# A change to a kernel

A Trainium2 kernel in raw Bass. Each change is traced through the code before it is run; then its result is given, and at the end why.

## The inputs

From the reference program:

~~~python
D_MODEL = 1024
BATCH = 1
SEQ = 256
DEPTH = 2
N_MEM = 256
N_MIXERS = 2
D_MIX = D_MODEL
XA_HEADS = 4
XA_HEAD_DIM = D_MODEL // 16
D_XA = XA_HEADS * XA_HEAD_DIM
D_TOK = D_MIX - D_XA
CONV_WIDTH = 3
ML_HEADS = 4
ML_HEAD_DIM = D_TOK // ML_HEADS
ML_CHUNK = 64
QK_CONV_WIDTH = 4
D_FF = 256 * int(math.ceil(8 * D_MODEL / 3 / 256))
LN_EPS = 1e-5
DEEPNORM_ALPHA = (2.0 * DEPTH) ** 0.25
DEEPNORM_BETA = (8.0 * DEPTH) ** -0.25
N_CONV_LAYERS = (DEPTH + 1) // 2
N_MLSTM_LAYERS = DEPTH // 2
D_IN_CONV = 3 * D_TOK + D_XA
D_IN_MLSTM = 4 * D_TOK + 2 * ML_HEADS + D_XA
DEPTH_2 = 1
CHUNK = 64
MAX_STREAM_CHUNKS = 64
POOL_WINDOWS = (2, 4, 8, 16)
POOL_GROUPS = len(POOL_WINDOWS)
D_POOL = D_MODEL // 2
POOL_GW = D_POOL // POOL_GROUPS
D_CONV = D_MODEL // 2
CONV_WIDTH_2 = 31
N_HEADS = 8
QK_NOPE = 64
QK_ROPE = 32
V_HEAD = 64
Q_LORA = 384
KV_LORA = 256
ROPE_THETA = 10000.0
Q_BLOCK = 128
N_BRANCH = 3
OFF_CONV = D_POOL
OFF_Q = OFF_CONV + 2 * D_CONV
N_EXPERTS = 16
def setup_inputs(seed=0):
    out = dict(first_inputs(seed))
    for name, value in second_inputs(seed + 1).items():
        if name != "x":
            out[name + "_2"] = value
    return out
def setup_inputs(seed=0):
    import zlib
    import numpy as np
    out = dict(_drawn_inputs(seed))
    spreads = {}
    factors = {'head_norm_g': 4.162,
     'b_gate_2': 2.727,
     'conv_b_2': 3.393,
     'conv_ln_g_2': 3.398,
     'conv_ln_b_2': 8.0,
     'q_norm_g_2': 8.0,
     'kv_norm_g_2': 4.369,
     'ln2_b_2': 2.796,
     'pool_scale_2': 5.841}
    for name, (base, spread) in spreads.items():
        noise = np.random.default_rng([zlib.crc32(name.encode()), seed]).standard_normal(out[name].shape)
        drawn = base * np.exp(spread * noise) if base else spread * noise
        out[name] = jnp.asarray(drawn.astype(out[name].dtype))
    for name, factor in factors.items():
        out[name] = (out[name] * factor).astype(out[name].dtype)
    return out
~~~

## The kernel

This version passes the check below. Parts that the changes do not touch are left out, as marked.

~~~python
import collections
import math
from contextlib import ExitStack
import numpy as np
import concourse.bass as bass
from concourse import mybir
from concourse.alu_op_type import AluOpType as ALU
D = 1024
T = 256
FF = 2816
NEXP = 16
NG = 4
# ... lines 13 to 17 left out
TILE = 2048
PI = math.pi
MIX_ORDER = (6, 0, 2, 4)
def weight_tiles():
    tiles = []
    def ffn(gate, up, down, gi, ui, di, chunks, up0, late=None):
        for c in range(chunks):
            tiles.append((gate, gi(c), 0, 8, *up0(0, c)))
            tiles.append((up, ui(c), 0, 8, *up0(1, c)))
            if c:
                tiles.append((down, di(c - 1), *late(c - 1), 0, D))
        tiles.append((down, di(chunks - 1), *late(chunks - 1), 0, D))
# ... lines 30 to 36 left out
    def mixed(l):
        for k in MIX_ORDER:
            tiles.append(("w_out", (l,), k, k + 2, 0, D))
# ... lines 40 to 72 left out
    tiles.append(("w_ukv_2", (0,), 0, 2, 0, D))
# ... lines 74 to 86 left out
    rows("w_out_2", (0,), 8, 0, D)
    tiles.append(("ple_proj_2", (0,), 0, 2, 0, D))
# ... lines 89 to 103 left out
AR = 10500
FIXED = 4
RANKED = NEXP - FIXED
HALVES = [[(0, 64, q), (64, 128, q + 1)] for q in (0, 2, 5, 7, 9)]
PIECES = HALVES + [[(32 * i, 32 * i + 32, 4) for i in range(3)] + [(96, 128, 11)], [(32 * i, 32 * i + 32, 12 + i) for i in range(4)]]
# ... lines 109 to 116 stand in the diff
def job_columns(n):
    return sorted({q for _, _, q in PIECES[n]})
def group_jobs(G):
    return range(2 * G - 1, 2 * G + 1) if G else range(1)
def group_of(n):
# ... lines 122 to 124 left out
GROUPS = JOBS // 2 + 1
# ... lines 126 to 132 left out
def expert_tiles(gated):
    order = []
    def parts(n, *js):
        if n < JOBS:
            order.extend((n, q, j) for j in js for q in job_columns(n))
# ... lines 138 to 142 left out
    for n in range(2, JOBS + 1):
# ... lines 144 to 149 left out
class Signal:
    def __init__(self, sem, step=1):
        self.sem, self.step, self.value, self.after, self.dry = sem, step, 0, {}, True
    def up(self, *events):
        self.value += self.step
        for event in events:
            self.after[event] = self.value
        return self.sem, self.step
    def at(self, *event):
        return self.sem, self.after.get(event, self.step) if self.dry else self.after[event]
    def now(self):
        return self.sem, max(self.value, self.step)
    def mark(self, *event):
        self.after[event] = self.value
    def knows(self, *event):
        return event in self.after
Pass = collections.namedtuple("Pass", "pe act dve whi_made wlo_made")
class Need:
    def __init__(self, e):
        self.e, self.met = e, {}
    def wait_ge(self, sem, value):
        if self.met.get(id(sem), 0) < value:
            self.e.wait_ge(sem, value)
            self.met[id(sem)] = value
# ... lines 174 to 218 left out
    def __init__(self, ar, at=0):
        self.ar, self.at = ar, at
# ... lines 221 to 224 left out
def program(nc, A, out):
# ... lines 226 to 229 left out
    with ctx:
        def sb(name, shape, dt=f32):
            return ctx.enter_context(nc.sbuf_tensor(name, shape, dt))
        def sem(name):
            return ctx.enter_context(nc.semaphore(name))
        raw = [sb(f"raw{i}", [128, TILE]) for i in range(NR)]
        ring_at = -(-nc.sbuf_base // 32) * 32
        whi = [sb(f"whi{i}", [128, TILE], f32r) for i in range(NS)]
        wlo = [sb(f"wlo{i}", [128, TILE], f32r) for i in range(NS)]
        hold = [nc.alloc_sbuf_tensor_at(f"hold{i}", [128, TILE], f32, offset=ring_at + 4 * TILE * i) for i in range(2 * NS)]
        x = sb("x", [128, 2, D])
        r = sb("r", [128, 2, D])
        xs_at = -(-nc.sbuf_base // 32) * 32
        xs = sb("xs", [128, 2, 8, T], f32r)
        xe = nc.alloc_sbuf_tensor_at("xe", [128, 2, 8, T], f32, offset=xs_at)
        xhi, xlo = xs[:, 0, :, :], xs[:, 1, :, :]
# ... lines 246 to 253 stand in the diff
        kT = sb("kT", [128, 2, 2, T])
        vm = sb("vm", [128, 2, 2, T])
        rsum = sb("rsum", [128, 2, 2])
        nmu = sb("nmu", [128, 2])
        dev = sb("dev", [128, 2])
        ve = sb("ve", [128, 2])
        rstd = sb("rstd", [128, 2])
# ... lines 261 to 268 left out
        def P(name, a=0, b=None):
            lo, hi = POFF[name]
            return par[:, lo + a:(hi if b is None else lo + b)]
        ident = P("ident")
        gbv = gb[:, :, :].rearrange("p a d -> p (a d)")
        pe, act, dve, pool = [Signal(sem(n)) for n in ("s_pe", "s_act", "s_dve", "s_pool")]
        whi_made, wlo_made = Signal(sem("s_whi")), Signal(sem("s_wlo"))
        pe2, act2, dve2 = [Signal(sem(n)) for n in ("o_pe", "o_act", "o_dve")]
        whi_made2, wlo_made2 = Signal(sem("o_whi")), Signal(sem("o_wlo"))
        main = Pass(pe, act, dve, whi_made, wlo_made)
# ... lines 279 to 292 stand in the diff
        for t in tiles:
            offs.append(offs[-1] + 128 * tile_width(t))
        main_tiles = len(tiles)
        slot = [i % NR for i in range(main_tiles)]
        prior = [i - NR if i >= NR else None for i in range(main_tiles)]
        out2_0 = next(i for i, t in enumerate(tiles) if t[0] == "w_out_2")
        etiles = [expert_tiles(v == 0) for v in range(PASSES)]
        enumber = [{t: i for i, t in enumerate(tiles_)} for tiles_ in etiles]
        esequence = [(v, i) for v in range(PASSES) for i in range(len(etiles[v]))]
        eplace = {vi: g for g, vi in enumerate(esequence)}
        ring = [g for g in range(len(esequence)) if g not in ONCE]
        turn_of = {g: k for k, g in enumerate(ring)}
        def i_slot(v, i):
            g = eplace[v, i]
            return WSLOTS + ONCE.index(g) if g in ONCE else turn_of[g] % WSLOTS
        place = {}
        def emptied(key):
            for s in (act, dve, act2, dve2):
# ... lines 311 to 322 left out
        class Memory:
            def __init__(self, arena, qT, pbuf):
                self.qT, self.pbuf = qT, pbuf.rearrange("p (h t n) -> p h t n", h=4, t=2)
                self.pT = [arena.take(2 * T).rearrange("p (m n) -> p m n", m=2) for _ in range(2)]
# ... lines 327 to 330 left out
        cz = [arena.take(2 * 258).rearrange("p (b n) -> p b n", b=2) for _ in range(2)]
        cacc = [arena.take(2 * T).rearrange("p (b n) -> p b n", b=2) for _ in range(2)]
# ... lines 333 to 344 left out
        zp = [arena.take(2 * 259).rearrange("p (b n) -> p b n", b=2) for _ in range(2)]
        qk = [[arena.take(2 * T).rearrange("p (b n) -> p b n", b=2) for _ in range(2)], [hf[:, s, :, :] for s in range(2)]]
        sc = [arena.take(384) for _ in range(2)]
        m1 = Memory(arena, qT1, gbv)
# ... lines 349 to 356 left out
        gin = ar[:, 0:2 * D]
# ... lines 358 to 383 left out
        G2 = [gb[:, s, 512 * h:512 * h + 512] for s in range(2) for h in range(2)]
# ... lines 385 to 392 left out
        sq = zc[:, :, 0:256]
        pTr = kT[:, 0, :, :]
        pp = blocks(ar[:, 0:2 * D], D)
        def held(i):
            return [hold[h * NS + i % NS][:, :] for h in range(2)]
        m4 = main_tiles - 4
        wslots = [ar[:, 2 * D + TILE * i:2 * D + TILE * (i + 1)] for i in range(3)]
        wslots += [raw[(m4 + i) % NR][:, :] for i in range(2)] + held(m4) + [raw[(m4 + 2 + i) % NR][:, :] for i in range(2)]
        wslots += held(m4 + 1) + held(m4 + 2) + held(m4 + 3)
# ... lines 402 to 408 stand in the diff
        earlier = arena.take(128)
        allone = arena.take(128)
        slot_i = arena.take(130).bitcast(i32)
        slot_row = arena.take(128)
        slot_col = arena.take(3)
# ... lines 414 to 437 left out
        wsl = arena.take(JOBS)
        xT7 = xe[:, 1, :, :]
        xes = [xe[:, 0, :, :], blocks(r[:, :, :].rearrange("p t d -> p (t d)"), T)]
# ... lines 441 to 458 left out
        def tensor(e):
# ... lines 460 to 466 left out
            class Tile:
                def __init__(self, name, n0=None, made=wlo_made):
                    self.i = i = st["tile"]
                    t = tiles[i]
                    assert t[0] == name and (n0 is None or t[4] == n0), (t, name, n0)
# ... lines 472 to 476 left out
                def used(self):
# ... lines 478 to 487 left out
            def x_rows(n, t=None):
                def wait(k):
# ... lines 490 to 492 left out
                    for t_ in range(2) if t is None else [t]:
                        need.wait_ge(*dve.at("xT", n, k // 4, t_))
                return wait
            def cols(o, w, c0, m, hi, lo, wait):
                for k in range(w.kb):
                    w.wait(k)
                    wait(k)
                    wh, wl = w.hi[:, k, c0:c0 + m], w.lo[:, k, c0:c0 + m]
# ... lines 501 to 504 left out
            def pair(key, w, hi, lo, wait, m=128):
# ... lines 506 to 508 left out
                ins.then_inc(*pe.up(("bank", key), w.used()))
            def parted(key, w, wait):
                for j in range(2):
# ... lines 512 to 521 left out
                    ins.then_inc(*pe.up(("bank", (*key, j)), *([w.used()] if j else [])))
            def parted_early(key, w, wait):
# ... lines 524 to 535 left out
                for j in range(2):
                    ins[j].then_inc(*pe.up(("bank", (*key, j)), *([w.used()] if j else [])))
            def rows_of(w, t, hi, lo, k0, mine, start, stop, wait, done=(), amid=()):
                for i, outs in enumerate([[o] for o in mine] if stop else [mine]):
                    for k in range(w.kb):
# ... lines 541 to 547 left out
                        for o, c0, c1 in outs:
                            mm(o, lh, w.hi[:, k, c0:c1], st_, False)
                        for o, c0, c1 in outs:
                            mm(o, lh, w.lo[:, k, c0:c1], False, False)
                        for o, c0, c1 in outs:
                            ins = mm(o, ll, w.hi[:, k, c0:c1], False, en)
                    if i < len(done):
                        ins.then_inc(*pe.up(*done[i]))
            def big_rows(tag, name, ntile, hi, lo, wait, splits=((0, 512), (512, 1024)), n0=None, hook={}, tail=False, amid=(), first_amid=(),
                         opened=None, turns={}):
                y = opened["y"] if opened else [claim(4 + j, "y", tag, j) for j in range(2)]
                outs = [[(y[i][:, 0:c1 - c0], c0, c1) for i, (c0, c1) in enumerate(splits)], None]
                for group in row_groups(ntile, tail, opened):
                    begun = opened and group[0] == 0
                    ws = opened["w"] if begun else [Tile(name, n0) for _ in group]
                    for t in range(1 if begun else 0, 2):
                        if (group[0], t) in turns:
                            turns[group[0], t]()
                        if outs[t] is None:
                            y = [claim(6 + j, "y", tag, 2 + j) for j in range(2)]
                            outs[t] = [(y[i][:, 0:c1 - c0], c0, c1) for i, (c0, c1) in enumerate(splits)]
                        for j, w in zip(group, ws):
                            stop = j == ntile - 1
                            done = [[("y", tag, t, i)] for i in range(2)] if stop else [[]]
                            done[-1] += [w.used()] if t else []
                            rows_of(w, t, hi, lo, w.k0, outs[t], j == 0, stop, lambda k, j=j: wait(j, k), done if stop or t else (),
# ... lines 574 to 579 left out
            def open_half(f, ws, t, wait, amid=()):
                b = bank("open", f, t)
                for i, w in enumerate(ws):
                    done = ([("bank", ("open", f, t))] if i else []) + ([w.used()] if t else [])
                    rows_of(w, t, xhi, xlo, 0, [(b[:, 256 * i:256 * i + 256], 0, 256)], True, True, wait, [done] if done else (),
# ... lines 585 to 593 left out
            def ffn(f, n, opened=None):
# ... lines 595 to 598 left out
                def down(w, t, c, done=()):
                    s = c % 2
                    rows_of(w, t, hhi[:, s, :, :], hlo[:, s, :, :], 0, outs(t), c == 0, c == CHUNKS - 1,
                            lambda k: need.wait_ge(*dve.at("hlo", f, c)), done)
                for c in range(CHUNKS):
# ... lines 604 to 612 left out
                    if 0 < c < CHUNKS - 1:
# ... lines 614 to 616 left out
                        down(w, 1, d, [[("down", f, d), w.used()]])
                    pend.append(c)
                ws = [Tile("ffn_w_down"), Tile("ffn_w_down")]
                for t in range(2):
                    down(ws[0], t, pend[0], [[ws[0].used()]] if t else ())
                    down(ws[1], t, pend[1], [[("y", ("ffn", f), t, 0)], [("y", ("ffn", f), t, 1)] + ([ws[1].used()] if t else [])])
# ... lines 623 to 638 left out
            def memory_values(l, amid):
                w, b = Tile("w_kv_mem", 256), bank("values", l)
                for t in range(2):
                    rows_of(w, t, mhi, mlo, 0, [(b[:, 256 * t:256 * t + 256], 0, 256)], True, True, mem_ready(l),
                            [[("bank", ("values", l)), w.used()]] if t else (), amid if t else ())
# ... lines 644 to 679 left out
            def mlstm_mixer():
                w, b = Tile("w_gates", 0), bank("gates")
                ins = cols(b[0:36, 0:256], w, 0, 36, xhi, xlo, x_rows(4))
                ins.then_inc(*pe.up(("bank", ("gates",)), w.used()))
# ... lines 684 to 767 left out
            for j, w in enumerate(latents["w"]):
                rows_of(w, 0, xhi, xlo, w.k0, [(latents["y"][i][:, 0:c1 - c0], c0, c1) for i, (c0, c1) in enumerate(latent)], j == 0, False,
# ... lines 770 to 788 left out
            for j in range(2):
                w = Tile("w_in_2", 0)
                for t in range(2):
                    done = ([("bank", ("pool", t))] if j else []) + ([w.used()] if t else [])
                    rows_of(w, t, xhi, xlo, w.k0, [(rows_p[t][:, :], 0, 512)], j == 0, j == 1, x_rows(6), [done] if done else ())
            def pool_means():
                for i in range(2):
                    b = bank("pooled", i)
                    need.wait_ge(*act.at("up", 1))
                    need.wait_ge(*means_in.at("means"))
# ... lines 799 to 812 left out
            for i, wdt in ((0, 512), (1, 256)):
                w = Tile("w_uq_2", 512 * i)
                for t in range(2):
                    rows_of(w, t, mhi[:, 4:7, :], mlo[:, 4:7, :], 0, [(y[2 * t + i][:, 0:wdt], 0, wdt)], True, True,
                            lambda k: need.wait_ge(*dve.at("latT", 1, 1)), [[("uq", i), w.used()]] if t else ())
# ... lines 818 to 821 left out
            for t in range(2):
                rows_of(w, t, hhi[:, 0, :, :], hlo[:, 0, :, :], 0, [(y[2 * t + i][:, :], 512 * i, 512 * i + 512) for i in range(2)], True, True,
                        lambda k: need.wait_ge(*dve.at("latT", 1, 1)), [[("y", "ukv", t, 0)], [("y", "ukv", t, 1)] + ([w.used()] if t else [])])
            gate = {"n": 0}
            def gate_half():
# ... lines 827 to 832 left out
                ins.then_inc(*pe.up(("bank", ("gate", n, j, f)), *([w.used()] if f else [])))
            def project(name, hi, lo, wait, banks):
                for j in range(2):
# ... lines 836 to 839 left out
                    ins.then_inc(*pe.up(("projected", name, j), w.used()))
# ... lines 841 to 846 left out
            def turn_qk(h):
# ... lines 848 to 850 left out
                for n, src in enumerate((qf, kf)):
                    for t in range(2):
                        ins = tr(b[0:96, 256 * n + 128 * t:256 * n + 128 * t + 128], src[:, t, h, :], 128)
# ... lines 854 to 899 left out
            need.wait_ge(*act.at("sq"))
            for t in range(2):
                for k in range(4):
                    ins = mm(b[:, t:t + 1], sq[:, k, 128 * t:128 * t + 128], ones[:, 0:1], k == 0, k == 3)
            ins.then_inc(*pe.up(("bank", ("var",))))
            gate_half()
            b = bank("rstd")
            need.wait_ge(*dve.at("dg"))
            mm(b[:, 0:256], ones, dg, True, True).then_inc(*pe.up(("bank", ("rstd",))))
# ... lines 909 to 914 left out
            def affinities(t):
# ... lines 916 to 918 left out
                need.wait_ge(*router_in.at("router"))
# ... lines 920 to 924 left out
            def gate_part(c, t, at=None, step=None):
# ... lines 926 to 929 left out
                need.wait_ge(*slot_in[i_slot(0, i)].at("we", 0, i))
                w = blocks(wslots[i_slot(0, i)], T)
# ... lines 932 to 935 left out
                if t:
                    ins.then_inc(*pe.up(("bank", ("pleg", c)), ("used", 0, "gate", c)))
            turned(7, 0)
            w = Tile("ple_proj_2")
            def embedded(t, n):
                b = bank("ple", t, n)
                rows_of(w, t, hhi[:, 0, :, :], hlo[:, 0, :, :], 0, [(b[:, :], 512 * n, 512 * n + 512)], True, True,
                        lambda k: need.wait_ge(*dve.at("pT")), [[("bank", ("ple", t, n))] + ([w.used()] if t and n else [])])
# ... lines 944 to 967 left out
            def experts(v, s):
                def job(n):
                    return JOBS * v + n
                def weights_in(n, q, j, width=D):
                    i = enumber[v][n, q, j]
                    need.wait_ge(*slot_in[i_slot(v, i)].at("we", v, i))
                    return blocks(wslots[i_slot(v, i)], width)
                def gather(G):
# ... lines 976 to 979 left out
                    for q in range(4):
                        b = bank("gather", v, G, q)
                        for k in range(2):
                            c = 128 * (2 * q + k)
                            for z, src in enumerate((tok_hi, tok_lo)):
                                for t in range(2):
                                    ins = mm(b[:, 256 * k:256 * k + w_], src[:, t, c:c + 128], gsel[:, t, 0:w_], z == 0 and t == 0,
# ... lines 987 to 997 left out
                def up(n, j):
                    if j == 0:
                        claim(4 + 2 * (n % 2), "egate", v, n)
                        claim(5 + 2 * (n % 2), "eup", v, n)
                    out = [place["egate", v, n], place["eup", v, n]]
                    c0 = group_at(n)
                    ws = [(p0, p1, weights_in(n, q, j)) for p0, p1, q in PIECES[n]]
                    need.wait_ge(*s.act.at("gx", v, group_of(n), j))
                    for k in (2 * j, 2 * j + 1):
                        for z in range(2):
                            for p0, p1, w in ws:
                                ins = mm(out[z][p0:p1, :], xes[group_of(n) % 2][:, k, c0 + p0:c0 + p1], w[:, k % 2, 512 * z:512 * z + 512], k == 0, k == 7)
                    ins.then_inc(*s.pe.up(("used", v, n, j), *([("up", v, n)] if j == 3 else [])))
# ... lines 1011 to 1019 left out
                    need.wait_ge(*(s.dve.at("posvT", v) if v else dve.at("empty", ("placesT",))))
                    for p0, p1, q in PIECES[n]:
                        ins = mm(b[p0:p1, 0:256], sel16[:, q, 0:p1 - p0], posvT if v else posT, True, True)
                    ins.then_inc(*s.pe.up(("bank", ("pbc", v, n))))
                def down(n, i):
                    b, j = bank("ey", v, n, i), 4 + i
# ... lines 1026 to 1034 stand in the diff
                def scatter(n, i):
                    need.wait_ge(*s.dve.at("T", v, n))
                    need.wait_ge(*s.dve.at("ysplit", v, n, i))
                    for t in range(2):
                        b = bank("back", v, n, i, t)
                        mm(b[:, :], tsel[:, n % 2, 128 * t:128 * t + 128], y_hi[:, 512 * i:512 * i + 512], True, False)
# ... lines 1041 to 1076 left out
                for n in range(2, JOBS + 1):
                    if n < JOBS:
                        up(n, 0)
                    turn_h(n - 1)
                    if n < JOBS:
                        up(n, 1)
                    if n % 2 == 0 and n + 1 < JOBS:
# ... lines 1084 to 1086 left out
                    for i in range(2):
                        down(n - 1, i)
                        if n == JOBS:
                            scatter_last(n - 1, i)
                    if n == JOBS:
# ... lines 1092 to 1103 left out
            with e.If_ne(reg, 0):
                for s in (pe, act, dve, pool, *raw_in, *slot_in):
# ... lines 1106 to 1108 left out
                pe2.mark("end")
                for s in (pe2, act2, dve2):
                    need.wait_ge(*s.at("end"))
        def scalar(e):
# ... lines 1113 to 1117 left out
            def round_tile(i):
                t = tiles[i]
                made = whi_made
                if i >= NS:
                    need.wait_ge(*pe.at("tile", i - NS))
                for n in range(len(part_cuts(t)) - 1):
                    c0, c1 = part_cols(i, n)
                    if i == 0:
                        need.wait_ge(*xT_in[n].at("xT"))
                        copy(xhi[:, 2 * n:2 * n + 2, :], xTr[:, 2 * n:2 * n + 2, :]).then_inc(*act.up(("xhi", 0, n)))
                    need.wait_ge(*(piece_in[i][n] if i < 2 else raw_in[slot[i]]).at("raw", i))
                    copy(whi[i % NS][:, c0:c1], raw_t[slot[i]][:, c0:c1]).then_inc(*made.up((i, n)))
            w = Stream(round_tile, main_tiles)
# ... lines 1131 to 1183 left out
            def load_gb(n, k):
                e.dma_start(gbv, A["ln"][k:k + 1, :].broadcast_to((128, 2 * D))).then_inc(*gb_in.up(("gb", n)))
# ... lines 1186 to 1188 left out
            def square(n, t):
                need.wait_ge(*act.now())
                need.wait_ge(*dve.at("nmu", n, t))
                e.activation(hfl, r[:, t, :], ACT.Square, bias=nmu[:, t:t + 1],
                             accum_out=dev[:, t:t + 1]).then_inc(*act.up(("sq", n, t)))
            def mem_round(l):
                need.wait_ge(*mem_in.at("memT", l))
# ... lines 1196 to 1314 left out
            ffn(0, between={3: lambda: load_gb(0, 0), 4: rotary, 6: lambda: mem_round(0)})
# ... lines 1316 to 1321 left out
            load_gb(1, 1)
# ... lines 1323 to 1329 left out
            load_gb(2, 2)
# ... lines 1331 to 1337 left out
            load_gb(3, 3)
# ... lines 1339 to 1344 left out
            e.dma_start(hn, A["rows"][:, 24:792].broadcast_to((128, 768))).then_inc(*hn_in.up(("hn",)))
            mlstm_mixer()
            need.wait_ge(*dve.at("mix", 1, 0))
            load_gb(4, 4)
# ... lines 1349 to 1354 left out
            load_gb(5, 5)
# ... lines 1356 to 1358 left out
            e.dma_start(gin, A["ln"][6:7, :].broadcast_to((128, 2 * D))).then_inc(*gbin_in.up(("gin",)))
            e.dma_start(means, A["means"][:, :].rearrange("p (g n) -> p g n", g=4)).then_inc(*means_in.up(("means",)))
# ... lines 1361 to 1435 left out
            for _ in range(2):
# ... lines 1437 to 1442 left out
            def scores(h):
                need.wait_ge(*dve.at("mx_s", h))
                for t, (c0, c1) in enumerate(halves):
                    ins = e.activation(S[h % 3][:, c0:c1], S[h % 3][:, c0:c1], ACT.Exp, bias=mx_s[:, 2 * h + t:2 * h + t + 1],
# ... lines 1447 to 1458 left out
            need.wait_ge(*dve.at("centred"))
            e.activation(sq, ca, ACT.Square).then_inc(*act.up(("sq",)))
# ... lines 1461 to 1480 left out
            e.dma_start(pTr, blocks(A["pT"][:, :], T)).then_inc(*p_in.up(("pT",)))
# ... lines 1482 to 1487 left out
            load_gb(6, 7)
            need.wait_ge(*p_in.at("pT"))
# ... lines 1490 to 1508 left out
            turned(7, 1)
            embedded(1, 0)
            tokens(1)
            need.wait_ge(*pe.at("bank", ("router",)))
            e.activation(aff, blocks(place["router",][:, 0:32], 16), ACT.Sigmoid).then_inc(*act.up(("aff",), took(("router",))))
# ... lines 1514 to 1520 stand in the diff
                    for q in range(4):
                        need.wait_ge(*s.pe.at("bank", ("gather", v, G, q)))
                        if G > 1:
                            need.wait_ge(*s.pe.at("up", v, 2 * G - 4))
                        copy(xes[G % 2][:, 2 * q:2 * q + 2, 0:w_],
# ... lines 1526 to 1531 left out
                def turn_h(n):
                    need.wait_ge(*s.pe.at("bank", ("hT", v, n)))
                    if n > 1:
                        need.wait_ge(*s.pe.at("bank", ("ey", v, n - 2, 1)))
                    copy(hTb[:, n % 2, :, :], blocks(place["hT", v, n][:, :], 128)).then_inc(*s.act.up(took(("hT", v, n)), ("hT", v, n)))
                def take(n, i):
# ... lines 1538 to 1543 stand in the diff
                        gate_part(c)
                gather(0)
                silu(0)
                gather(1)
                turn_h(0)
                for i in range(2):
                    take(0, i)
                silu(1)
                for n in range(2, JOBS + 1):
                    turn_h(n - 1)
                    if n == 2 and s is main:
                        load_flag()
                    if n % 2 == 0 and n + 1 < JOBS:
# ... lines 1557 to 1561 left out
                    if n < JOBS:
# ... lines 1563 to 1576 left out
            with e.Else():
                for s in (pe, act, dve, pool, *raw_in, *slot_in):
# ... lines 1579 to 1581 left out
                act2.mark("end")
                for s in (pe2, act2, dve2):
                    need.wait_ge(*s.at("end"))
                last_norm()
        def vector(e):
# ... lines 1587 to 1589 left out
            def rest_tile(i):
                hi_made, made = whi_made, wlo_made
                if i >= NS:
                    need.wait_ge(*pe.at("tile", i - NS))
                for n in range(len(part_cuts(tiles[i])) - 1):
                    c0, c1 = part_cols(i, n)
# ... lines 1596 to 1599 left out
                    e.tensor_tensor(wlo[i % NS][:, c0:c1], raw_t[slot[i]][:, c0:c1], whi[i % NS][:, c0:c1].bitcast(f32),
                                    ALU.subtract).then_inc(*made.up((i, n)))
            w = Stream(rest_tile, main_tiles)
            def rest(lo, src, hi, event, scale=None):
                need.wait_ge(*act.at(*event))
                if scale is None:
                    return e.tensor_tensor(lo, src, hi.bitcast(f32), ALU.subtract)
                return e.scalar_tensor_tensor(out=lo, in0=src, scalar=scale, in1=hi.bitcast(f32), op0=ALU.mult, op1=ALU.subtract)
# ... lines 1608 to 1636 left out
                        then(e.tensor_tensor(corr[j], corr[j], place["up", f, c, j][:, 0:256], ALU.add), took(("up", f, c, j)))
# ... lines 1638 to 1656 left out
            def mean(n, t):
                need.wait_ge(*dve.at("r", n, t, 1))
                e.tensor_scalar(nmu[:, t:t + 1], rsum[:, t, 0:1], rsum[:, t, 1:2], -1.0 / D, ALU.add,
# ... lines 1660 to 1664 left out
            def centre(n, t, gbt, loaded):
                need.wait_ge(*loaded)
                need.wait_ge(*dve.at("nmu", n, t))
                e.scalar_tensor_tensor(out=x[:, t, :], in0=r[:, t, :], scalar=nmu[:, t:t + 1], in1=gbt[:, 0:D], op0=ALU.add,
                                       op1=ALU.mult).then_inc(*dve.up(("centred", n, t)))
            def variance(n, t):
                eps = 4 * LN_EPS if n in TWICE else LN_EPS
                need.wait_ge(*act.at("sq", n, t))
                e.tensor_scalar(ve[:, t:t + 1], dev[:, t:t + 1], 1.0 / D, eps, ALU.mult, ALU.add).then_inc(*dve.up(("ve", n, t)))
            def scaled(n, t, gbt, dst=x):
                need.wait_ge(*dve.at("centred", n, t))
                need.wait_ge(*pool.at("rstd", n, t))
                for h in range(2):
                    sums_too = {} if dst is x else {"accum_out": rsum[:, t, h:h + 1]}
                    e.scalar_tensor_tensor(out=half_of(dst, t, h), in0=half_of(x, t, h), scalar=rstd[:, t:t + 1],
                                           in1=gbt[:, D + 512 * h:D + 512 * h + 512], op0=ALU.mult, op1=ALU.add,
# ... lines 1681 to 1686 left out
            def layer_norm(n, tag, half, loaded, fill=(), opening=False):
                sums(n, 0, tag, half)
                centre(n, 0, gbv, loaded)
                variance(n, 0)
                scaled(n, 0, gbv)
# ... lines 1692 to 1699 left out
                centre(n, 1, gbv, loaded)
# ... lines 1701 to 1703 left out
                if opening:
# ... lines 1705 to 1708 left out
                    scaled(n, 1, gbv)
                    turned(n, 1)
                    w.ahead(1)
                else:
                    scaled(n, 1, gbv)
# ... lines 1714 to 1720 left out
            def rotary():
                ang, kk, rr, ab = [cw[:, i, :, :] for i in range(4)]
                need.wait_ge(*pos_in.at("pos"))
                then(e.tensor_copy(posf, posi[:, :]))
                need.wait_ge(*par_in.at("par"))
# ... lines 1726 to 1734 left out
                src = ang
                for c in (C1, C2, C3):
                    then(e.scalar_tensor_tensor(out=rr, in0=kk, scalar=-c, in1=src, op0=ALU.mult, op1=ALU.add))
                    src = rr
# ... lines 1739 to 1791 left out
            def mlstm_mixer():
# ... lines 1793 to 1855 left out
                need.wait_ge(*hn_in.at("hn"))
# ... lines 1857 to 1868 left out
            need.wait_ge(*x_in.at("x"))
            layer_norm(1, ("ffn", 0), True, gb_in.at("gb", 0), [lambda: w.tile(1), lambda: w.tile(1)])
            conv_mixer()
            w.rows(4, tail=True)
            layer_norm(2, "out0", False, gb_in.at("gb", 1), opening=True)
            ffn(1, True, {6: lambda: mem_rest(1)})
            layer_norm(3, ("ffn", 1), True, gb_in.at("gb", 2), [lambda: w.tile(1)], opening=True)
            ffn(2, True)
            layer_norm(4, ("ffn", 2), True, gb_in.at("gb", 3), [lambda: w.tile(1)])
            mlstm_mixer()
            w.rows(4, {0: mlstm_turned}, tail=True)
            layer_norm(5, "out1", False, gb_in.at("gb", 4), opening=True)
# ... lines 1881 to 1999 left out
            def scores(h):
# ... lines 2001 to 2005 left out
                for t, (c0, c1) in enumerate(halves):
                    ins = e.tensor_reduce(mx_s[:, 2 * h + t:2 * h + t + 1], S[i][:, c0:c1], X, ALU.max, negate=True)
# ... lines 2008 to 2024 left out
            e.tensor_tensor(ca, ca, place["mean",][:, 0:256].unsqueeze(1).to_broadcast([128, 4, 256]),
                            ALU.subtract).then_inc(*dve.up(("centred",), took(("mean",))))
# ... lines 2027 to 2038 left out
            need.wait_ge(*pe.at("bank", ("rstd",)))
            need.wait_ge(*dve.at("centred"))
            e.tensor_tensor(ca, ca, place["rstd",][:, 0:256].unsqueeze(1).to_broadcast([128, 4, 256]),
                            ALU.mult).then_inc(*dve.up(("normed",), took(("rstd",))))
# ... lines 2043 to 2062 left out
            layer_norm(7, "out2", False, gb_in.at("gb", 6), [lambda: w.tile(1)])
# ... lines 2064 to 2066 left out
            def first_max(oh, src, n, *events):
                m_ = small[:, 0:2]
                dd = desc[:, :, 0:n]
                then(e.tensor_reduce(m_, src, X, ALU.max))
                then(e.tensor_tensor(oh, src, m_.unsqueeze(2).to_broadcast([128, 2, n]), ALU.is_equal))
# ... lines 2072 to 2075 left out
            def route():
                need.wait_ge(*act.at("aff"))
                need.wait_ge(*brow_in.at("brow"))
# ... lines 2079 to 2137 left out
            def experts(v, s, part=range(JOBS + 1), amid=None):
# ... lines 2139 to 2153 left out
                if part is None:
# ... lines 2155 to 2173 left out
                def take(n, i):
                    need.wait_ge(*s.act.at("yhi", v, n, i))
                    c0, c1 = 512 * i, 512 * i + 512
                    e.tensor_tensor(y_lo[:, c0:c1], place["ey", v, n, i][:, :], y_hi[:, c0:c1].bitcast(f32),
                                    ALU.subtract).then_inc(*s.dve.up(("ysplit", v, n, i), took(("ey", v, n, i))))
                def add(n, i):
                    if n == JOBS - 1 and v in (0, PASSES - 1):
                        return
                    for t in range(2):
                        need.wait_ge(*s.pe.at("back", v, n, i, t))
                        xa = half_of(x, t, i)
                        if n or v > 1:
                            need.wait_ge(*s.dve.at("added", t, *((v, n - 1) if n else (v - 1, JOBS - 1)), i))
                        elif v:
# ... lines 2188 to 2215 left out
                if 0 in part:
                    if v:
                        for t in range(2):
                            need.wait_ge(*dve.at("columns"))
                            if v > 1:
                                need.wait_ge(*s.pe.at("picked", v - 1, GROUPS - 1))
                                need.wait_ge(*s.pe.at("bank", ("pbc", v - 1, JOBS - 1)))
# ... lines 2223 to 2228 left out
                    if s is main:
# ... lines 2230 to 2241 left out
                for n in part:
                    if n < 2:
                        continue
                    if n == 2 and s is main:
                        load_flag()
                    if n % 2 == 0 and n + 1 < JOBS:
                        weights(group_of(n + 1))
                        if n + 3 < JOBS:
                            pick(group_of(n + 3))
                    columns(n - 1)
                    for i in range(2):
                        take(n - 1, i)
                        if i == 0 and n == JOBS and amid:
# ... lines 2255 to 2259 left out
                    if n < JOBS:
# ... lines 2261 to 2272 left out
            def last_add(t, h, s=dve):
                y = place["back", 0, JOBS - 1, h, t]
                need.wait_ge(*pe.at("back", 0, JOBS - 1, h, t))
# ... lines 2276 to 2278 left out
            def first_halves(s=dve):
                for t in range(2):
                    last_add(t, 0, s)
            def last_norm():
                for t in range(2):
                    last_add(t, 1)
                    mean(8, t)
                for t in range(2):
                    centre(8, t, gbv, gb_in.at("gb", 7))
                    variance(8, t)
                for t in range(2):
                    scaled(8, t, gbv)
            experts(0, main, range(JOBS))
            met, value = dict(need.met), dve.value
            with e.If_ne(reg, 0):
                experts(0, main, (JOBS,), first_halves)
                dve.mark("end")
                for s in (pe, act, dve, pool, *raw_in, *slot_in):
                    need.wait_ge(*s.at("end"))
                for t in range(2):
                    for n in range(2):
                        xa = half_of(x, t, n)
                        e.tensor_tensor(xa, xa, place["back", 0, JOBS - 1, n, t][:, :],
                                        ALU.add).then_inc(*dve2.up(("added", t), took(("back", 0, JOBS - 1, n, t))))
                for v in range(1, PASSES):
                    experts(v, over)
                dve2.mark("end")
                for s in (pe2, act2, dve2):
                    need.wait_ge(*s.at("end"))
                first_halves(dve2)
                need.wait_ge(*dve2.now())
                last_norm()
            need.met, dve.value = met, value
            with e.Else():
                experts(0, main, (JOBS,), first_halves)
                last_norm()
        def gpsimd(e):
# ... lines 2316 to 2319 left out
            def rstd_of(n, t):
                need.wait_ge(*dve.at("ve", n, t))
                e.tensor_tensor(rstd[:, t:t + 1], ve[:, t:t + 1], mhalf[:, 0:1], ALU.pow).then_inc(*pool.up(("rstd", n, t)))
# ... lines 2323 to 2410 left out
            with e.If_ne(reg, 0):
                for s in (pe2, act2, dve2):
# ... lines 2413 to 2415 left out
        def sync(e):
            need = Need(e)
            def load(i, c0=0, c1=None, landed=None):
                w = tile_width(tiles[i])
                src = A["ws"][offs[i]:offs[i] + 128 * w].rearrange("(p c) -> p c", c=w)
                c1 = w if c1 is None else c1
                if prior[i] is not None:
# ... lines 2423 to 2441 stand in the diff
                elif wslot_after[turn_of[g]] is None:
                    need.wait_ge(*pe.at("bank", ("rstd",)))
                elif wslot_after[turn_of[g]][0] == "raw":
                    i_ = wslot_after[turn_of[g]][1]
                    need.wait_ge(*wlo_made.at(i_, len(part_cuts(tiles[i_])) - 2))
                else:
                    need.wait_ge(*pe.at(*wslot_after[turn_of[g]]))
                if n == "gate":
                    src = A["wg"][128 * j:128 * j + 128, :]
                elif q < FIXED:
                    row = EROWS * (RANKED + q) + 128 * j
                    src = A["we"][row:row + 128, :]
                elif isinstance(e, Counting):
                    src = A["we"][0:128, :]
                else:
                    if j == 0:
                        need.wait_ge(*dve.at("rows"))
# ... lines 2459 to 2465 stand in the diff
                e.dma_start(xTr[:, 2 * n:2 * n + 2, :], blocks(A["xT"][:, :], T)[:, 2 * n:2 * n + 2, :]).then_inc(*xT_in[n].up(("xT",)))
                load(0, *part_cols(0, n), piece_in[0][n])
            for n in range(4):
                load(1, *part_cols(1, n), piece_in[1][n])
            for i in range(2, NR):
                load(i)
            for i in range(NR, main_tiles):
                if i == 6:
                    e.dma_start(par[:, :], A["par"][:, :]).then_inc(*par_in.up(("par",)))
                    e.dma_start(posi[:, :], A["pos"][:, :]).then_inc(*pos_in.up(("pos",)))
                if i == 10:
                    e.dma_start(memT, blocks(A["memT"][:, :], T)).then_inc(*mem_in.up(("memT", 0)))
                if i == 14:
                    e.dma_start(x[:, :, :], A["x"][0].rearrange("(t p) d -> p t d", p=128)).then_inc(*x_in.up(("x",)))
                    e.dma_start(brow[:, :], A["rows"][:, 0:24].broadcast_to((128, 24))).then_inc(*brow_in.up(("brow",)))
                if i == again:
# ... lines 2482 to 2484 left out
                        need.wait_ge(*dve.at("xT", 2, 1, t))
                    e.dma_start(memT, blocks(A["memT"][:, :], T)).then_inc(*mem_in.up(("memT", 1)))
                load(i)
                if i == out2_0:
                    for n in range(4):
# ... lines 2490 to 2499 stand in the diff
            reg = e.alloc_register("flag_sp")
            e.reg_load(reg, flag[0:1, 1:2].bitcast(i32))
            met = dict(need.met)
            with e.If_ne(reg, 0):
                for s in (pe, act, dve, pool, *raw_in, *slot_in):
                    need.wait_ge(*s.at("end"))
                for v in range(1, PASSES):
                    for i in range(len(etiles[v])):
                        load_expert(v, i)
                for s in (pe2, act2, dve2):
# ... lines 2510 to 2512 left out
            for t in range(2):
                for h in range(2):
                    need.wait_ge(*dve.at("x", 8, t, h))
                    e.dma_start(half_of(ov, t, h), half_of(x, t, h)).then_inc(*out_in.up(("out", t, h)))
            need.wait_ge(*out_in.at("out", 1, 1))
        for engine in (tensor, scalar, vector, gpsimd, sync):
            engine(Counting())
        for s in every:
            s.value, s.dry = 0, False
        with nc.Block() as block:
            @block.sync
            def _(e):
                sync(e)
            @block.scalar
            def _(e):
                scalar(e)
            @block.vector
            def _(e):
                vector(e)
            @block.gpsimd
            def _(e):
                gpsimd(e)
            @block.tensor
            def _(e):
# ... lines 2537 to 2545 left out
def lay_out(inputs):
# ... lines 2547 to 2558 left out
    up = a["exp_w_up_2"][0].reshape(NEXP, 4, 2, 128, D).transpose(0, 1, 3, 2, 4).reshape(NEXP, 4, 128, 2 * D)
    down = a["exp_w_down_2"][0].reshape(NEXP, 4, 128, 2, 512).transpose(0, 3, 2, 1, 4).reshape(NEXP, 2, 128, 2 * D)
    we = np.concatenate([up, down], axis=1).reshape(NEXP * EROWS, 2 * D)
# ... lines 2562 to 2586 left out
    ln = np.stack([np.concatenate([p, q]) for p, q in zip(g, b)])
# ... lines 2588 to 2594 left out
    wg = a["ple_gate_2"][0].reshape(8, 128, GATES, T).transpose(2, 1, 0, 3).reshape(GATES * 128, 2 * D)
    wr = a["w_router_2"].reshape(8, 128, NEXP).transpose(1, 0, 2).reshape(128, -1)
    return {"ws": ws, "we": we, "wg": wg, "wr": wr, "par": par, "means": np.ascontiguousarray(means), "ln": ln, "rows": np.ascontiguousarray(rows), "x": a["x"], "xT": token_major_T(a["x"][0]),
            "memT": token_major_T(a["mem"][0]), "pT": token_major_T(a["p_2"][0, 0]), "pos": a["positions_2"].reshape(2, 128).T}
def kernel(**inputs):
# ... lines 2600 to 2607 left out
    out = nc.dram_tensor("out_0", (1, T, D), mybir.dt.float32, kind="ExternalOutput").ap()
# ... lines 2609 to 2611 left out
~~~

## The check

Each version is built for the chip and then run in the instruction-level simulator with its race detector on. The run must end, and the outputs must be finite and agree with the reference within bounds. A version can fail by a data race, a semaphore race, a deadlock, NaN or inf, wrong values, a read of memory that it has not written, or a refusal by the build. The simulator fills memory that was never written with NaN and refuses most reads of bytes that still belong to an earlier tile.

## Change 1, to the kernel above

~~~diff
--- before.py
+++ after.py
@@ -109,8 +109,8 @@
 ROOM = 4 * [64] + [96] + 6 * [64] + 5 * [32]
 JOBS, PASSES = len(PIECES), 4
 WSLOTS = 15
-LATE = 3 * 512
-ONCE = (0, 8)
+LATE = (2 * 512, 3 * 512, 4 * 512)
+ONCE = (0, 8, 12, 17)
 EROWS = 768
 def halved(v, n, j):
     return (v, n, j) == (0, JOBS - 1, 5)
@@ -246,8 +246,10 @@
         mhi = sb("mhi", [128, 8, T], f32r)
         mlo = sb("mlo", [128, 8, T], f32r)
         hf = sb("hf", [128, 2, 2, T])
+        hs_at = -(-nc.sbuf_base // 32) * 32
         hhi = sb("hhi", [128, 2, 2, T], f32r)
         hlo = sb("hlo", [128, 2, 2, T], f32r)
+        hs = nc.alloc_sbuf_tensor_at("hs", [128, TILE], f32, offset=hs_at)
         gb = sb("gb", [128, 2, D])
         par = sb("par", [128, NPAR])
         brow = sb("brow", [128, 24])
@@ -279,14 +281,14 @@
         over = Pass(pe2, act2, dve2, whi_made2, wlo_made2)
         raw_in = [Signal(sem(f"s_raw{i}"), 16) for i in range(NR)]
         slot_in = [Signal(sem(f"s_slot{i}"), 16) for i in range(WSLOTS + len(ONCE))]
-        late_in = [Signal(sem(f"s_late{i}"), 16) for i in range(4)]
+        late_in = [[Signal(sem(f"s_late{k}{i}"), 16) for i in range(4)] for k in range(2)]
         par_in, brow_in, pos_in, x_in, mem_in, p_in, gb_in, gbin_in, hn_in, out_in = [
             Signal(sem(n), 16) for n in ("s_par", "s_brow", "s_pos", "s_x", "s_mem", "s_p", "s_gb", "s_gbin", "s_hn", "s_out")]
         xT_in = [Signal(sem(f"s_xT{q}"), 16) for q in range(4)]
         piece_in = [[Signal(sem(f"s_piece{i}{q}"), 16) for q in range(4)] for i in range(2)]
         means_in = Signal(sem("s_means"), 16)
         router_in = Signal(sem("s_router"), 16)
-        every = [pe, act, dve, pool, whi_made, wlo_made, pe2, act2, dve2, whi_made2, wlo_made2, *raw_in, *slot_in, *late_in, *xT_in, *piece_in[0], *piece_in[1],
+        every = [pe, act, dve, pool, whi_made, wlo_made, pe2, act2, dve2, whi_made2, wlo_made2, *raw_in, *slot_in, *late_in[0], *late_in[1], *xT_in, *piece_in[0], *piece_in[1],
                  par_in, brow_in, pos_in, x_in, mem_in, p_in, gb_in, gbin_in, hn_in, out_in, means_in, router_in]
         tiles = weight_tiles()
         offs = [0]
@@ -402,7 +404,7 @@
         wslot_after = [None] * 3 + [("raw", m4), ("raw", m4 + 1)] + [("tile", m4)] * 2 + [("raw", m4 + 2), ("raw", m4 + 3)]
         wslot_after += [("tile", m4 + 1 + i) for i in range(3) for h in range(2)]
         assert len(wslots) == len(wslot_after) == WSLOTS
-        wslots += [xe[:, 0, :, :].rearrange("p b n -> p (b n)"), r[:, :, :].rearrange("p t d -> p (t d)")]
+        wslots += [xe[:, 0, :, :].rearrange("p b n -> p (b n)"), r[:, :, :].rearrange("p t d -> p (t d)"), hs[:, :], gbv]
         arena = Arena(ar, 2 * D + 3 * TILE)
         sel16 = vm[:, :, :, :].rearrange("p a b n -> p (a b n)")[0:16].rearrange("p (q n) -> p q n", n=64)
         hTb = kT[:, :, :, :].rearrange("p a b n -> p a (b n)").rearrange("p a (k n) -> p a k n", n=128)
@@ -1026,9 +1028,9 @@
                     need.wait_ge(*s.act.at("hT", v, n))
                     ws = [(p0, p1, q, weights_in(n, q, j, 512)) for p0, p1, q in PIECES[n]]
                     for k in range(4):
-                        if halved(v, n, j) and k == 3:
+                        if halved(v, n, j) and k > 1:
                             for c, q in enumerate(job_columns(n)):
-                                need.wait_ge(*late_in[c].at("late", q))
+                                need.wait_ge(*late_in[k - 2][c].at("late", k - 2, q))
                         for p0, p1, q, w in ws:
                             ins = mm(b[p0:p1, :], hTb[:, n % 2, k, p0:p1], w[:, k, :], k == 0, k == 3)
                     ins.then_inc(*s.pe.up(("bank", ("ey", v, n, i)), ("used", v, n, j)))
@@ -1514,7 +1516,6 @@
             embedded(1, 1)
             normed(7)
             gate_part(0)
-            load_gb(7, 8)
             def experts(v, s):
                 def gather(G):
                     w_ = 128 * len(group_jobs(G))
@@ -1538,6 +1539,8 @@
                     need.wait_ge(*s.pe.at("bank", ("ey", v, n, i)))
                     if n:
                         need.wait_ge(*s.pe.at("back", v, n - 1, i, 1))
+                    if (v, n, i) == (0, 0, 0):
+                        need.wait_ge(*pe.at("used", 0, 0, 5))
                     copy(y_hi[:, 512 * i:512 * i + 512], place["ey", v, n, i][:, :]).then_inc(*s.act.up(("yhi", v, n, i)))
                 def gate(c):
                     if v == 0:
@@ -2423,19 +2426,24 @@
                     need.wait_ge(*wlo_made.at(prior[i], len(part_cuts(tiles[prior[i]])) - 2))
                 e.dma_start(raw_t[slot[i]][:, c0:c1], src[:, c0:c1]).then_inc(*(landed or raw_in[slot[i]]).up(("raw", i)))
             rows_of = {}
-            def load_expert(v, i, late=False):
+            def load_expert(v, i, late=None):
                 n, q, j = etiles[v][i]
                 at, g = i_slot(v, i), eplace[v, i]
-                if late:
-                    e.dma_start(wslots[at][:, LATE:2 * D], A["we"][bass.ds(rows_of[q] + 128 * j, 128), LATE:2 * D] if q in rows_of else
-                                A["we"][0:128, LATE:2 * D]).then_inc(*late_in[job_columns(n).index(q)].up(("late", q)))
+                if late is not None:
+                    c0, c1 = LATE[late:late + 2]
+                    e.dma_start(wslots[at][:, c0:c1], A["we"][bass.ds(rows_of[q] + 128 * j, 128), c0:c1] if q in rows_of else
+                                A["we"][0:128, c0:c1]).then_inc(*late_in[late][job_columns(n).index(q)].up(("late", late, q)))
                     return
-                if g in ONCE:
-                    if ONCE.index(g):
-                        need.wait_ge(*dve.at("centred", 7, 1))
-                        need.wait_ge(*act.at("sq", 7, 1))
-                    else:
-                        need.wait_ge(*pe.at("bank", ("rstd",)))
+                if g == ONCE[0]:
+                    need.wait_ge(*pe.at("bank", ("rstd",)))
+                elif g == ONCE[1]:
+                    need.wait_ge(*dve.at("centred", 7, 1))
+                    need.wait_ge(*act.at("sq", 7, 1))
+                elif g == ONCE[2]:
+                    need.wait_ge(*pe.at("tile", main_tiles - 1))
+                elif g == ONCE[3]:
+                    for t in range(2):
+                        need.wait_ge(*dve.at("x", 7, t, 1))
                 elif turn_of[g] >= WSLOTS:
                     v_, i_ = esequence[ring[turn_of[g] - WSLOTS]]
                     need.wait_ge(*(over if v_ else main).pe.at("used", v_, *[etiles[v_][i_][m] for m in (0, 2)]))
@@ -2459,7 +2467,7 @@
                         rows_of[q] = e.value_load(first_row[0:1, q:q + 1], min_val=0, max_val=EROWS * 15)
                     src = A["we"][bass.ds(rows_of[q] + 128 * j, 128), :]
                 if halved(v, n, j):
-                    e.dma_start(wslots[at][:, 0:LATE], src[:, 0:LATE]).then_inc(*slot_in[at].up(("we", v, i)))
+                    e.dma_start(wslots[at][:, 0:LATE[0]], src[:, 0:LATE[0]]).then_inc(*slot_in[at].up(("we", v, i)))
                 else:
                     e.dma_start(wslots[at], src).then_inc(*slot_in[at].up(("we", v, i)))
             for n in range(4):
@@ -2490,10 +2498,14 @@
                         load_expert(0, n)
             need.wait_ge(*dve.at("merged", 3))
             e.dma_start(wr, blocks(A["wr"][:, :], NEXP)).then_inc(*router_in.up(("router",)))
-            for i in (*range(4, 8), *range(9, 15), 8, *range(15, len(etiles[0]))):
+            for i in (*range(4, 8), 9, 10, 11, 13, 14, 8, 15, 17, 16, 18, 12, *range(19, len(etiles[0]))):
                 load_expert(0, i)
-            for i in range(len(etiles[0]) - len(job_columns(JOBS - 1)), len(etiles[0])):
-                load_expert(0, i, late=True)
+            for late in range(2):
+                for i in range(len(etiles[0]) - len(job_columns(JOBS - 1)), len(etiles[0])):
+                    load_expert(0, i, late)
+            n, _, j = etiles[0][ONCE[3]]
+            need.wait_ge(*pe.at("used", 0, n, j))
+            e.dma_start(gbv, A["ln"][8:9, :].broadcast_to((128, 2 * D))).then_inc(*gb_in.up(("gb", 7)))
             for s in (*raw_in, *slot_in):
                 s.mark("end")
             need.wait_ge(*dve.at("flag"))
~~~

### Trace

**Step 1. The hunks, in order.**
- `LATE` becomes the cuts (1024, 1536, 2048). `ONCE` grows to (0, 8, 12, 17).
- `hs` is a 2048-column float view placed at the start of `hhi`, over `hhi` and `hlo`.
- `late_in` becomes two lists of four semaphores, and `every` lists both.
- `wslots` gains `hs` and `gbv` as once-only slots 17 and 18.
- PE `down` waits per late piece for k = 2 and k = 3.
- ACT loses `load_gb(7, 8)`.
- ACT `take` gains a wait on `("used", 0, 0, 5)`.
- SP `load_expert` takes a late index and gates four once-only tiles separately.
- The first part of a halved tile ends at column 1024.
- SP loads in a new order, issues two late rounds, then loads `gbv` row 8 with `gb_in.up(("gb", 7))`.

**Step 2. Sizes of the new views.** `hhi` and `hlo` are each 2·2·256 = 1024 words per partition, 4096 bytes. That is a multiple of 32, so the two lie together, and `hs` covers exactly 8192 bytes. `gb` is 2·1024 = 2048 words, one expert tile. Both fit, and neither adds space. The index `WSLOTS + ONCE.index(g)` reaches 18, while `slot_in` has 15 + 4 = 19 entries. These counts agree.

**Step 3. Late pieces.** For the last job, `job_columns(6)` is [12, 13, 14, 15], so four semaphores per round suffice. The tile is viewed as 4 blocks of 512. Blocks 0 and 1 come from columns 0:1024 under `slot_in`. Block 2 is `LATE[0:2]` = 1024:1536, and block 3 is `LATE[1:3]` = 1536:2048. PE waits on `late_in[0][c]` at k = 2 and `late_in[1][c]` at k = 3, with event names matching `("late", late, q)`. Each semaphore gets one increment of 16. The split closes.

**Step 4. Ring order.** Without 0, 8, 12 and 17 the ring is 1–7, 9, 10, 11, 13, 14, 15, 16, 18, 19 and on. Tile 13 takes turn 10, 14 turn 11, 15 turn 12, 16 turn 13, 18 turn 14, and 19 turn 15, which is slot 0 again. Turn 12 waits for tile m4+2; turns 13 and 14 wait for tile m4+3, which is `main_tiles - 1`. Tile 19 waits for the use of tile 1. SP issues ring tiles in ascending order, so no ring slot is taken out of turn.

**Step 5. Is `hs` written too early, or overwritten too early?** Tile 12 waits for `pe.at("tile", main_tiles - 1)`. The `ple_proj_2` tile reads `hhi[:, 0]` and signals `w.used()` only at t = n = 1, after its earlier reads. The new ACT wait holds the first `y_hi` copy until job 0's `j = 5` matmuls have finished, which fits `y_hi` lying in these bytes. The lines that place `y_hi` and fix tile 12's identity are left out. No fault follows from the printed ones.

**Step 6. Does that ACT wait close a cycle?** `take(0, 0)` now needs `down(0, 1)`. In the printed PE loop both `down` calls run together, and `scatter_last` comes between them only at n = JOBS. The lines for job 0 are left out, so this stays unproven either way.

**Step 7. `gbv` as a tile slot.** Tile 17 waits for `dve.at("x", 7, t, 1)` for both t, the last reads of norm 7's gain and bias. The final SP load of row 8 waits for PE's use of tile 17. As data movement this is ordered. The remaining question is what the `gb_in` counts become now that SP increments a semaphore that ACT alone incremented in the printed lines.

**Step 8. Counts in the dry pass.** The engines run as `(tensor, scalar, vector, gpsimd, sync)`. ACT comes first, so `load_gb(0..6)` records 16, 32, 48, 64, 80, 96 and 112. SP then records `("gb", 7)` as 128. Those would be right at run time.

**Step 9. Counts in the real pass.** `for s in every: s.value, s.dry = 0, False` resets the running value, and `gb_in` is in `every`. The block then lists `@block.sync` first and `@block.scalar` second. `up` does `self.value += self.step` and overwrites `self.after[event]`.
- SP is emitted first, so `("gb", 7)` becomes 16.
- ACT follows from 16: `("gb", 0)` becomes 32, `("gb", 1)` 48, and so on to `("gb", 6)` at 128.
- The vector function is emitted after that and reads these rewritten values through `self.after[event]`.

The recorded thresholds follow emission order, whereas the semaphore follows execution order. With one incrementing engine these are the same; with two they differ.

**Step 10. What the chip sees.** DVE reaches `layer_norm(1, ("ffn", 0), True, gb_in.at("gb", 0), ...)`. Its `centre(1, 0, gbv, loaded)` waits for `gb_in >= 32`. ACT has issued only `load_gb(0, 0)` inside `ffn(0)`, giving 16. The next increment could come from `load_gb(1, 1)` on ACT, or from SP's load at the far end.

SP's load stands behind the use of expert tiles, far after norm 1. On ACT, norm 1 needs `square(1, 1)`, which waits for `dve.at("nmu", 1, 1)`. In `layer_norm`, `centre(n, 0, ...)` precedes the work for t = 1, so DVE has not produced that value. The exact lines around `load_gb(1, 1)` are left out, but the buffer's reuse puts it after norm 1's work.

So DVE waits for 32 at a count of 16, ACT waits for DVE, and SP's increment waits for the whole chain behind them.

**Step 11. Could it escape as a race instead?** If `load_gb(1, 1)` had no wait on norm 1, DVE would pass at 32, but with row 1 overwriting row 0 under its reads. That would need the left-out lines to drop ordering that the original required for this same buffer, so it is unlikely. For `("gb", 7)` the threshold of 16 would also be far too low, but execution does not get that far.

**Step 12. Weighing.** The view sizes, late pieces, ring order and gates on the new slots hold as far as they are printed. The certain fault is the shared `gb_in`: emitting SP first shifts every ACT threshold up by 16. The forecast is a hang at the first layer norm of the main pass, with DVE waiting for a second load that cannot be issued.

Verdict before the run: it deadlocks (chance of passing: 6 in 100).

### Result

The version deadlocked.

~~~text
DeadlockException: Deadlock detected!
simulate(): machine quiescent with 53 timeline(s) still parked — deadlock:
  core 0 I-10352: parked on SemWait { wait: SyncWait { sync_type: semaphore, id: 102, ant_name: Some("s_dve"), wait_mode: sem_ge_imm, wait_value: Some(112), wait_reg: None }, receive_overhead_ns: 29 }
  core 0 I-10371:
~~~

## Trying a fix

Step 9 found this fault and step 10 its effect: emitting SP first adds 16 to each ACT threshold of `gb_in`. The message, cut after `I-10371`, shows `I-10352` waiting for `s_dve` >= 112 without naming its engine; it is likely PE at norm 1. SP's load needs its own semaphore.

~~~diff
--- before.py
+++ after.py
@@ -289,6 +289,7 @@
         means_in = Signal(sem("s_means"), 16)
         router_in = Signal(sem("s_router"), 16)
+        gb_last_in = Signal(sem("s_gblast"), 16)
         every = [pe, act, dve, pool, whi_made, wlo_made, pe2, act2, dve2, whi_made2, wlo_made2, *raw_in, *slot_in, *late_in[0], *late_in[1], *xT_in, *piece_in[0], *piece_in[1],
-                 par_in, brow_in, pos_in, x_in, mem_in, p_in, gb_in, gbin_in, hn_in, out_in, means_in, router_in]
+                 par_in, brow_in, pos_in, x_in, mem_in, p_in, gb_in, gbin_in, hn_in, out_in, means_in, router_in, gb_last_in]
         tiles = weight_tiles()
         offs = [0]
@@ -2288,5 +2289,5 @@
                     mean(8, t)
                 for t in range(2):
-                    centre(8, t, gbv, gb_in.at("gb", 7))
+                    centre(8, t, gbv, gb_last_in.at("gb", 7))
                     variance(8, t)
                 for t in range(2):
@@ -2506,5 +2507,5 @@
             n, _, j = etiles[0][ONCE[3]]
             need.wait_ge(*pe.at("used", 0, n, j))
-            e.dma_start(gbv, A["ln"][8:9, :].broadcast_to((128, 2 * D))).then_inc(*gb_in.up(("gb", 7)))
+            e.dma_start(gbv, A["ln"][8:9, :].broadcast_to((128, 2 * D))).then_inc(*gb_last_in.up(("gb", 7)))
             for s in (*raw_in, *slot_in):
                 s.mark("end")
~~~

ACT alone raises `gb_in` again, so norm 1 waits for 16 and the later norms for their own loads. The last norm waits for 16 on a semaphore raised once, by SP. One semaphore is added and no SBUF. The early hang may have hidden a fault in the reuse of `hs`, in the wait inside `take` or in a left-out wait on the old event, but the printed ordering supports a pass. Chance of passing: 80 in 100.

The patched version passed the check.

The pass confirms that SP's increment of `gb_in` caused the deadlock: only that semaphore changed, and the moved load, the once-only slots, the late pieces and the wait in `take` all stayed. The patch cures the fault and gives up nothing of the change beyond one more semaphore. That `I-10352` belongs to PE at norm 1 was a guess at left-out lines, which the run does not settle. The patched version was not run on a chip.

## Why change 1 failed

The deciding rule comes from the code: `up` assigns thresholds in the order in which the engines are emitted, while a semaphore counts increments in the order in which they execute. Before the change ACT also issued `load_gb(7, 8)`, so the printed `gb_in` increments came from one engine and the two orders agreed.

A chip would hang too (not run): the Trainium skill's page on debugging hangs lists unsatisfiable semaphore waits as a cause.

The trace in hindsight. Step 9 decided it, and step 10 followed it to the stuck wait. The closing words of step 9, "with two they differ", go too far: with two incrementing engines the orders may differ, and in the dry pass of step 8 they would have agreed. As for the rest, the view sizes, the late pieces and the ring turns of steps 2 to 4 also hold. Steps 10 and 11 rested on left-out lines for what holds `load_gb(1, 1)`; the deadlock agrees with them. Steps 5 and 6 left open where `y_hi` lies, what tile 12 is, and whether the new ACT wait closes a cycle. The patched version keeps that wait and those placements, so they do not deadlock or race in the simulator.

To carry over. When more than one engine raises a semaphore, as when a DMA moves to another engine but keeps its semaphore, and thresholds come from a running count, compare the order in which the engines are emitted with the order in which their increments execute.
